# A change to a kernel

A Trainium2 kernel in Tile. Each change is traced through the code before it is run; then its result is given, and at the end why.

## The inputs

From the reference program:

~~~python
D_MODEL = 1024
BATCH = 1
SEQ = 512
DEPTH = 1
HG_HEADS = 4
HG_HEAD_K = 128
HG_HEAD_V = 128
HG_KEY = HG_HEADS * HG_HEAD_K
HG_VAL = HG_HEADS * HG_HEAD_V
GLA_HEADS = 4
GLA_HEAD_K = 64
GLA_HEAD_V = 128
GLA_KEY = GLA_HEADS * GLA_HEAD_K
GLA_VAL = GLA_HEADS * GLA_HEAD_V
GLA_GATE_RANK = 16
GLA_GATE_NORMALIZER = 16.0
MIX_WIDTH = HG_VAL + GLA_VAL
IN_SPLITS = (HG_KEY, HG_KEY, HG_VAL, HG_VAL, GLA_KEY, GLA_KEY, GLA_VAL, GLA_GATE_RANK, GLA_VAL)
IN_WIDTH = sum(IN_SPLITS)
CHUNK = 64
PEER_HEADS = 8
PEER_N_KEYS = 128
PEER_N_EXPERTS = PEER_N_KEYS * PEER_N_KEYS
PEER_QUERY_DIM = 256
PEER_HALF = PEER_QUERY_DIM // 2
PEER_TOPK = 16
PEER_BLOCK = 128
EPS = 1e-6
D_MIX = D_MODEL
HEAD_DIM = 64
RET_WIDTH = D_MIX // 2
SB_WIDTH = D_MIX - RET_WIDTH
N_RET_HEADS = RET_WIDTH // HEAD_DIM
N_SB_HEADS = SB_WIDTH // HEAD_DIM
RET_CHUNK = 128
SB_BLOCK = 128
ROPE_BASE = 10000.0
IN_COLS = 4 * RET_WIDTH + 3 * SB_WIDTH
N_KEYS = 128
N_EXPERTS = N_KEYS * N_KEYS
def setup_inputs(seed=0):
    out = dict(first_inputs(seed))
    for name, value in second_inputs(seed + 1).items():
        if name != "x":
            out[name + "_2"] = value
    return out
def setup_inputs(seed=0):
    import zlib
    import numpy as np
    out = dict(_drawn_inputs(seed))
    spreads = {}
    factors = {'hg_lower_logits': 3.486,
     'hg_norm_g': 2.736,
     'sb_q_gain_2': 2.977,
     'sb_k_gain_2': 3.081,
     'gla_norm_g': 3.164,
     'norm2_g': 2.691}
    for name, (base, spread) in spreads.items():
        noise = np.random.default_rng([zlib.crc32(name.encode()), seed]).standard_normal(out[name].shape)
        drawn = base * np.exp(spread * noise) if base else spread * noise
        out[name] = __import__('jax').numpy.asarray(drawn.astype(out[name].dtype))
    for name, factor in factors.items():
        out[name] = (out[name] * factor).astype(out[name].dtype)
    return out
~~~

## The kernel

This version passes the check below. Parts that the changes do not touch are left out, as marked.

~~~python
from contextlib import ExitStack
from itertools import zip_longest
import numpy as np
import concourse.bacc as bacc
import concourse.bass as bass
import concourse.tile as tile
from concourse import mybir
from concourse.bass_utils import run_bass_kernel_spmd
F32 = mybir.dt.float32
F32R = mybir.dt.float32r
BF16 = mybir.dt.bfloat16
I32 = mybir.dt.int32
# ... lines 13 to 18 left out
T = 512
NT = 4
D = 1024
NK = 8
EPS = 1e-6
NE = 128
SPANS = (64, 32, 16, 8, 4, 2, 1)
STAIR = ((0, 1, 16), (1, 1, 8), (2, 1, 5), (3, 1, 4), (4, 1, 3), (5, 3, 2), (8, 8, 1))
NCAND = sum(n * m for _, n, m in STAIR)
GRP = 2
NEARLY = 28
NHELD = 0
# ... lines 31 to 36 stand in the diff
YS = 2
YH = 1
LP0 = 4
OB = 5
SLAB = 32
RAW = 4
XB = 8
MP1 = 1
MP2 = 2
# ... lines 46 to 54 left out
SHP = 3
RP_ACT = (0, 512, 1024)
PICK_MM = (45, 30, 30) + 8 * (27,) + (54,)
QUAD_MM = 13
LAST_MM = 8
PK = 2
LAG = 3
# ... lines 62 to 67 stand in the diff
class K:
    def __init__(self, ctx, tc, a):
        self.tc, self.nc, self.a = tc, tc.nc, a
        nc = self.nc
        self.const = ctx.enter_context(tc.tile_pool(name="const", bufs=1))
        self.strm = ctx.enter_context(tc.tile_pool(name="strm", bufs=2))
        self.ps = ctx.enter_context(tc.tile_pool(name="ps", bufs=2, space=PSUM))
        self.dram = ctx.enter_context(tc.tile_pool(name="dram", bufs=1, space=DRAM))
# ... lines 76 to 83 left out
        self.XH = c.tile([128, NK, T], F32R, name="XH")
        self.XL = c.tile([128, NK, T], F32R, name="XL")
    def mm_tile(self, name, shape=(128, 512), tag="mm"):
        return self.ps.tile(list(shape), F32, name=name, tag=tag, bufs=4 if tag == "mm" else 2)
    def mm3(self, out, lH, lL, rH, rL, start, stop):
        mm = self.nc.tensor.matmul
        mm(out, lH, rH, start=start, stop=False)
        mm(out, lH, rL, start=False, stop=False)
        mm(out, lL, rH, start=False, stop=stop)
    def split(self, H, L, src, engine=None):
        self.nc.scalar.activation(H, src, AF.Copy)
        return (engine or self.nc.vector).tensor_tensor(L, src, H.bitcast(F32), op=ALU.subtract)
    def ln_exp(self):
        self.nc.scalar.preload_act_table_set("natural_log_exp_and_others")
    def rstd(self, pool, y, n, name, eps=EPS):
        nc, g = self.nc, y.shape[1]
# ... lines 100 to 105 left out
        else:
            e = eps if len(eps.shape) == 2 else r.rearrange("p (c h) -> p c h", c=eps.shape[1])
            nc.vector.scalar_tensor_tensor(e, e, 1.0 / n, eps, op0=ALU.mult, op1=ALU.add)
        nc.gpsimd.tensor_tensor(r, r, self.mhalf.to_broadcast([128, g]), op=ALU.pow)
# ... lines 110 to 116 left out
        self.nc.scalar.activation(junk, src, AF.Square, scale=1.0 / 32, accum_out=out)
    def turn(self, xn, t):
        nc, c = self.nc, slice(t * 128, (t + 1) * 128)
        for half in range(2):
# ... lines 121 to 125 left out
            H, L = (x[:, 4 * half:4 * half + 4, c] for x in (self.XH, self.XL))
            nc.scalar.activation(H, p, AF.Copy)
            nc.vector.tensor_tensor(L, p, H.bitcast(F32), op=ALU.subtract)
    def half_mean(self, pool, t, half):
        rs = pool.tile([128, 1], F32, name=f"rh{t}", tag="rrh", bufs=NT)
        j = pool.tile([128, D], F32, name="rsj", tag="rsj", bufs=1)
        self.square_mean(rs, j[:, :512], half)
        return rs
    def rms_rows(self, pool, t, row, gain, out=None, shift=None, known=None):
        nc = self.nc
        rs = pool.tile([128, 1], F32, name=f"rs{t}", tag="rrs", bufs=NT)
        j = pool.tile([128, D], F32, name="rsj", tag="rsj", bufs=1)
        o = 512 if known is not None else 0
        self.square_mean(rs, j[:, o:], row[:, o:])
        yield
        if known is None:
            nc.vector.tensor_scalar(rs, rs, EPS, None, op0=ALU.add)
        else:
            nc.vector.scalar_tensor_tensor(rs, rs, EPS, known, op0=ALU.add, op1=ALU.add)
        nc.gpsimd.tensor_tensor(rs, rs, self.mhalf, op=ALU.pow)
        if out is None:
            out = pool.tile([128, D], F32, name=f"xn{t}", tag="xn", bufs=NT)
        yield
        for c in HALVES:
            c = slice(*c)
            nc.vector.scalar_tensor_tensor(out[:, c], row[:, c], rs, gain[:, c], op0=ALU.mult, op1=ALU.mult)
            if shift is not None:
                (nc.gpsimd if t < SHP else nc.vector).tensor_tensor(out[:, c], out[:, c], shift[:, c], op=ALU.add)
        yield
        self.turn(out, t)
class Steps:
    def __init__(self, gens=()):
        self.waiting, self.live, self.ready = list(gens), [], 0
    def add(self, gen):
        self.waiting.append(gen)
    def step(self):
        if self.waiting:
            self.live.append(self.waiting.pop(0))
        going = [g for g in self.live[::-1] if next(g, g) is not g][::-1]
        self.ready += len(self.live) - len(going)
        self.live = going
    def until(self, n=NT):
        while self.ready < n:
            self.step()
# ... lines 170 to 176 stand in the diff
        n = self.at
        if n < len(self.srcs):
            self.raw[n] = self.K_.strm.tile([128, 1024], F32, name="sr", tag="raw", bufs=RAW)
            self.K_.nc.sync.dma_start(self.raw[n], self.srcs[n])
            self.at += 1
    def ready(self, n):
        K_, nc = self.K_, self.K_.nc
        while self.cut <= min(n, len(self.srcs) - 1):
# ... lines 185 to 190 stand in the diff
            (nc.gpsimd if self.on_pool(self.cut) else nc.vector).tensor_tensor(L, raw, H.bitcast(F32), op=ALU.subtract)
            self.part[self.cut] = H, L
# ... lines 193 to 199 stand in the diff
        self.items, self.at, self.gen = [], 0, None
    def add(self, gen, gate=lambda: True):
        self.items.append((gen, gate))
    def step(self):
        while self.at < len(self.items) and self.items[self.at][1]():
            if next(self.items[self.at][0], self) is not self:
                return True
            self.at += 1
        return False
    def run(self, count):
        for _ in range(count):
            if not self.step():
                return
    def need(self, item):
        while self.at <= item and self.step():
            pass
    def wait(self, item):
        self.need(item)
        while self.at <= item:
            yield
            self.need(item)
def weave(chains, filler, per, lag):
    live = []
    while chains or live:
        if chains and (not live or len(live) == 1 and live[0][1] >= lag):
            live.append([chains.pop(0), 0])
        for c in list(live):
            if next(c[0], c) is c:
# ... lines 228 to 230 left out
def columns(K_, ws, n, done):
    H, L = ws.take(n)
    p = K_.mm_tile("pc", tag="u")
    for k in range(NK):
        s = slice(k * 128, (k + 1) * 128)
        for i, (w, x) in enumerate(((H, K_.XH), (H, K_.XL), (L, K_.XH))):
            K_.nc.tensor.matmul(p, w[:, s], x[:, k, :], start=k == 0 and i == 0, stop=k == NK - 1 and i == 2)
            yield
    done(p)
def token_rows(K_, ws, n, XH, XL, tags, done, between=iter(()), steps=None, tail=False, order=range(NK)):
    outs = [K_.mm_tile(f"tr{t}", tag=tags[t]) for t in range(NT)]
    def part(u, t, w):
        for j in range(2):
            n, k = 2 * u + j, order[2 * u + j]
            s, c = slice(t * 128, (t + 1) * 128), slice(j * 512, (j + 1) * 512)
            K_.mm3(outs[t], XH[:, k, s], XL[:, k, s], w[0][:, c], w[1][:, c], n == 0, n == NK - 1)
        if u == 3:
            done(t, outs[t])
    for pair, together in ((0, steps is not None), (2, tail)):
        if together:
            w = [ws.take(n + pair), ws.take(n + pair + 1, False)]
            for t in range(NT):
                if steps:
                    steps.until(t + 1)
                for i in range(2):
                    part(pair + i, t, w[i])
            next(between, None)
        else:
            for u in (pair, pair + 1):
                w = ws.take(n + u)
                for t in range(NT):
                    part(u, t, w)
                next(between, None)
class Product:
    def __init__(self, K_, ws, n, XH, XL, order=range(NK)):
        self.K_, self.ws, self.n, self.XH, self.XL, self.order = K_, ws, n, XH, XL, order
# ... lines 267 to 278 left out
def gated_linear(K_, pool, q, k, lg, heads, vt, masks, ones, done, qz=None, through=None):
# ... lines 280 to 292 left out
        by = lambda x: x.rearrange("p (b t) -> p b t", t=2 * s)
# ... lines 294 to 309 left out
        for i, (r0, rn, _) in enumerate(heads):
            nc.scalar.activation(qz[r0:r0 + rn, i], q[r0:r0 + rn], AF.Copy)
    for _ in range(SY):
# ... lines 313 to 318 left out
    for _ in range(SZ):
# ... lines 320 to 327 left out
    S = []
    PT = [pool.tile([128, NT, 128], F32, name=f"PT{i}", tag=f"PT{i}", bufs=2) for i in range(nh)]
    for li, s in enumerate(levels):
# ... lines 331 to 342 left out
        for i, (r0, rn, _) in enumerate(heads):
            if s:
                p4 = p[:, i * 256:(i + 1) * 256].rearrange("p (c t) -> p c t", c=NT)
            else:
                p = K_.mm_tile("psc")
                for c in range(NT):
                    cs = slice(c * 128, (c + 1) * 128)
# ... lines 350 to 353 left out
            elif s == 64:
                nc.scalar.activation(PT[i][0:64, :, 64:128], p4[0:64], AF.Copy)
            elif s == 32:
# ... lines 357 to 359 left out
            else:
                odd = lambda x: x.rearrange("p c (b t) -> p c b t", t=2 * s)[:, :, :, s:]
                m = odd(masks[:, li:li + 1, :].to_broadcast([128, NT, 128]))
# ... lines 363 to 372 left out
        if li in (3, 4, 5):
# ... lines 374 to 376 left out
            S.append(pool.tile([128, vn], F32, name=f"S{c}", tag=f"S{c}", bufs=2))
# ... lines 378 to 385 left out
    for i, (r0, rn, vb) in enumerate(heads):
        po = K_.mm_tile("po", tag="acc")
        for c in range(NT):
            cs = slice(c * 128, (c + 1) * 128)
            nc.tensor.matmul(po[:, cs], PT[i][:, c], vt[c][:, vb * 128:(vb + 1) * 128], start=True, stop=c == 0)
            if c:
                nc.tensor.matmul(po[:, cs], qe[r0:r0 + rn, cs], S[c - 1][r0:r0 + rn, i * 128:(i + 1) * 128],
                                 start=False, stop=True)
        tails.append(done(i, po))
        next(tails[-1])
# ... lines 396 to 405 stand in the diff
    lgt = load("lgt", [128, 2, 4], a["hg_lower_logits"])
# ... lines 407 to 418 stand in the diff
    le = pool.tile([128, 2, 4], F32, name="le")
    nc.vector.tensor_tensor(le, lgt, lm[:, None, :].to_broadcast([128, 2, 4]), op=ALU.subtract)
    nc.scalar.activation(le, le, AF.Exp)
    ls = pool.tile([128, 4], F32, name="ls")
    nc.vector.tensor_tensor(ls, le[:, 0], le[:, 1], op=ALU.add)
    lb = pool.tile([128, 4], F32, name="lb")
# ... lines 425 to 429 left out
    hn = pool.tile([128, 2], F32, name="hn")
    nc.vector.tensor_scalar(hn, hng, 0.5, None, op0=ALU.mult)
    vg = [pool.tile([128, 512], F32, name=f"vg{t}") for t in range(NT)]
    tl = lambda name, bufs=2: pool.tile([128, T], F32, name=name, tag=name, bufs=bufs)
# ... lines 434 to 438 left out
    def low_rank():
        p = K_.mm_tile("plow", tag="u")
        for k in range(NK):
            K_.mm3(p[:16, :], wlh[:, k * 16:(k + 1) * 16], wll[:, k * 16:(k + 1) * 16],
                   K_.XH[:, k, :], K_.XL[:, k, :], k == 0, k == NK - 1)
        nc.scalar.activation(low, p[:16, :], AF.Copy)
    key2 = [pool.tile([128, 2, T], F32, name=f"key{i}", tag=f"key{i}") for i in range(2)]
    keys = [key2[hd // 2][:, hd % 2] for hd in range(4)]
    logs = [pool.tile([128, T], F32, name=f"log{hd}") for hd in range(6)]
    def forget(hd):
        def f(p):
            nc.scalar.activation(keys[hd], p, AF.Tanh, scale=0.5)
            nc.vector.tensor_scalar(keys[hd], keys[hd], om[:, hd:hd + 1], lb[:, hd:hd + 1], op0=ALU.mult, op1=ALU.add)
        return f
    with K_.tc.manual_schedule():
        token_rows(K_, ws, 4, K_.XH, K_.XL, ["acc", "acc", "mm", "mm"], v_done(vg))
        low_rank()
        ab = []
        for pr in range(2):
            pz = K_.mm_tile("pz")
            nc.tensor.matmul(pz, wgu[:, pr * 128:(pr + 1) * 128], low, start=True, stop=True)
            ab.append(tl("o"))
# ... lines 461 to 474 left out
    raw, gate = {}, {}
    def keep(key, scale=1.0):
# ... lines 477 to 534 left out
def by_halves(K_, ws, steps):
    w, out = [], [K_.mm_tile("qy") for _ in range(2)]
    for half in range(2):
# ... lines 538 to 541 left out
        for (H, L), p in zip(w, out):
            for k in range(NK):
                s = slice(k * 128, (k + 1) * 128)
                K_.mm3(p[:, c], H[:, s], L[:, s], K_.XH[:, k, c], K_.XL[:, k, c], k == 0, k == NK - 1)
            if half:
                ws.ready(ws.cut)
    return out
def top_k(K_, pool, ws, first, subk, TV, TI, side):
    nc = K_.nc
    def scores(hp, qT):
# ... lines 552 to 555 left out
        S = [sc[:, t * 128:(t + 1) * 128] for t in range(NT)]
        V, X = ([y[t][:, hp // 2, hp % 2, :] for t in range(NT)] for y in (TV, TI))
        rest = [pool.tile([128, 128], F32, name="rest", tag="rest", bufs=NT) for _ in range(NT)]
        for lo in (0, 8):
# ... lines 560 to 563 left out
            if lo == 0:
                for t in range(NT):
                    nc.vector.match_replace(rest[t], V[t][:, 0:8], S[t], -3.0e38)
                S = rest
    last = None
    for hp in range(16):
        if hp < len(first):
            p = first[hp]
        else:
            H, L = ws.take(hp)
            p = K_.mm_tile("qy")
            for k in range(NK):
                s = slice(k * 128, (k + 1) * 128)
                K_.mm3(p, H[:, s], L[:, s], K_.XH[:, k, :], K_.XL[:, k, :], k == 0, k == NK - 1)
        qT = pool.tile([128, T], F32, name="qT", tag="qT", bufs=2)
        nc.scalar.activation(qT, p, AF.Copy)
        if last:
            scores(hp - 1, last)
        if side:
            side(hp - 16, pool)
# ... lines 584 to 593 stand in the diff
    for src, dst in ((TV, cand), (TF, code)):
        o = 0
        for a0, n, m in STAIR:
            nc.vector.tensor_tensor(
                dst[:, :, o:o + n * m].rearrange("p h (n m) -> p h n m", m=m),
                src[:, :, 0, a0:a0 + n][:, :, :, None].to_broadcast([128, 8, n, m]),
                src[:, :, 1, 0:m][:, :, None, :].to_broadcast([128, 8, n, m]), op=ALU.add)
# ... lines 601 to 603 left out
    for h0 in (0, 4):
        heads = range(h0, h0 + 4)
        rest = [t([128, NCAND], f"rest{h % 4}") for h in heads]
# ... lines 607 to 619 left out
    nc.vector.tensor_copy(posf, pos.rearrange("p h k -> p (h k)"))
    g = t([128, 128], "g") if keep is None else keep[1]
    g3 = g.rearrange("p (h k) -> p h k", h=8)
    nc.vector.tensor_tensor(g3, best, best[:, :, 0:1].to_broadcast([128, 8, 16]), op=ALU.subtract)
    waiting = []
    def reduced():
        q, eq = waiting.pop(0)
# ... lines 627 to 644 stand in the diff
    nc.vector.tensor_tensor(g3, g3, sm[:, :, None].to_broadcast([128, 8, 16]), op=ALU.mult)
    if keep is not None:
        nc.vector.tensor_copy(keep[0], posf)
        return
    sel = t([128, 2, 128], "sel")
    i1, i2 = sel[:, 0], sel[:, 1]
# ... lines 651 to 660 left out
    out.append(idx)
class Gathered:
    def __init__(self, K_, pool, rows, hn, U, V):
        self.K_, self.rows, self.hn, self.U, self.V = K_, rows, hn, U, V
        t = lambda n, c, dt=F32: pool.tile([128, c], dt, name=n)
        self.ids, self.g, self.a = t("gid", 128, I32), t("gg", 128), t("ga", 128)
        self.n, self.queue = 0, []
    def fetch(self, upto):
        while self.n < min(256, upto):
            v, s = divmod(self.n, 128)
            r = self.rows.tile([128, D], F32, name="gr", tag="gr", bufs=5)
            self.K_.nc.gpsimd.indirect_dma_start(out=r, out_offset=None, in_=self.V if v else self.U,
                                                 in_offset=bass.IndirectOffsetOnAxis(ap=self.ids[:, s:s + 1], axis=0))
            self.queue.append((v, s, r))
            self.n += 1
    def use(self, upto):
        nc = self.K_.nc
        while self.queue and self.n - len(self.queue) < upto:
            v, s, r = self.queue.pop(0)
            w = self.a[:, s:s + 1]
            if not v:
                nc.vector.scalar_tensor_tensor(r, r, 1.0, self.hn, op0=ALU.mult, op1=ALU.mult, accum_out=w)
# ... lines 683 to 696 left out
        self.K_, self.ws, self.first, self.order, self.tile, self.done = K_, ws, first, order, tile, done
        self.mm = 0
    def run(self, count):
        K_, nc = self.K_, self.K_.nc
        for _ in range(count):
# ... lines 702 to 719 left out
def when():
    n = NE // GRP
    early = [p + FRONT for p in spread(NEARLY, n - FRONT)]
    return early, [p for p in range(n) if p not in early]
def in_order():
    return [g * GRP + j for part in when() for g in part for j in range(GRP)]
class Ahead:
    def __init__(self, K_, wq, sub, U, bufs):
        pool = lambda name: K_.tc.tile_pool(name=name, bufs=1, reuse_waits="tile", side="right")
        self.best, self.query = ExitStack(), ExitStack()
        tv = self.best.enter_context(pool("tv"))
        self.TV = [tv.tile([128, 8, 2, 16], F32, name=f"TV{t}") for t in range(NT)]
        self.TI = [tv.tile([128, 8, 2, 16], U32, name=f"TI{t}") for t in range(NT)]
        self.qp = self.query.enter_context(pool("qy"))
        self.subk = self.qp.tile([128, 16, 128], F32, name="subk")
        self.ws = Stream(K_, [wq[hp] for hp in range(16)] + [U[e] for e in in_order()],
                         lambda i: i >= LP0 and i < 16 + GRP * NEARLY and i % POOL_L == 0, self.qp, 2, bufs)
        K_.nc.sync.dma_start(self.subk, sub)
        self.ws.ready(1)
def peer(K_, ctx, hn, ah, first, V, UN, VN, side, end):
    nc, tc = K_.nc, K_.tc
    slabs = TD // SLAB
    gd = K_.dram.tile([slabs, 128, NE, SLAB], F32, name="gd", tag="gd", bufs=2)
    ad = K_.dram.tile([NE, 128, TD], F32, name="ad", tag="ad", bufs=2)
    inner = ExitStack()
    gp = ctx.enter_context(tc.tile_pool(name="gt", bufs=1, reuse_waits="tile"))
    pool = inner.enter_context(tc.tile_pool(name="pe", bufs=1, reuse_waits="tile"))
    n = NE // GRP
    early, late = when()
    held = [early[i] for i in spread(NHELD, NEARLY)]
    A = {}
    def a_tile(e):
        if e // GRP in held:
            return pool.tile([128, TD], F32, name=f"A{e}", tag=f"A{e}", bufs=1)
        return pool.tile([128, TD], F32, name="A", tag="A", bufs=GRP * (FRONT + 2))
    def done(e, t):
        p = e // GRP
        if p in early and p not in held:
            nc.sync.dma_start(ad[e], t)
        else:
            A[e] = t
    inw = Inward(K_, ah.ws, 16, in_order(), a_tile, done)
    gat = Gathered(K_, gp, pool, hn, UN, VN)
    TV, TI = ah.TV, ah.TI
    with ah.best as c1:
        with ah.query:
# ... lines 766 to 773 stand in the diff
        gat.fetch(2)
        for t in range(1, NT):
            idx, waiting, fresh_ = found[t - 1], [], []
            ahead = picks[t + 1] if t + 1 < NT else iter(())
            for q in range(32 + LAG):
                if q < 32:
                    o1 = tk.tile([128, 4, 128], F32, name="o1", tag="o1", bufs=OB)
                    o2 = tk.tile([128, 4, 128], F32, name="o2", tag="o2", bufs=OB)
                    x = slice(4 * q, 4 * q + 4)
                    for o, i in ((o1, 0), (o2, 1)):
                        nc.vector.tensor_tensor(o, K_.iota[:, None, :].to_broadcast([128, 4, 128]),
                                                idx[:, i, x][:, :, None].to_broadcast([128, 4, 128]), op=ALU.is_equal)
                    fresh_.append((o1, x))
                while len(fresh_) > MLAG or q >= 32 and fresh_:
                    o, y = fresh_.pop(0)
                    nc.gpsimd.tensor_tensor(o, o, idx[:, 2, y][:, :, None].to_broadcast([128, 4, 128]), op=ALU.mult)
                if q < 32:
                    waiting.append((o1, o2))
                    if q % DOT == DOT - 1:
                        gat.use(gat.n - 2)
                        gat.fetch(gat.n + 1)
                    if q % PK == 0:
                        next(ahead, None)
                    inw.run(QUAD_MM if t + 1 < NT else LAST_MM)
                if q < LAG:
                    continue
                r = q - LAG
                o1, o2 = waiting.pop(0)
                p = K_.mm_tile("pg")
                for i in range(4):
# ... lines 804 to 810 stand in the diff
                    for i in range(0, 128, 32):
                        nc.scalar.dma_start(gd[((t - 1) * 128 + 4 * r) // SLAB, :, i:i + 32], st[:, i:i + 32])
            for _ in ahead:
                pass
        inw.run(GRP * NEARLY * 24 - inw.mm)
    pv = inner.enter_context(tc.tile_pool(name="pv", bufs=1, reuse_waits="tile", side="right"))
    gat.acc, gat.acc2 = (pv.tile([128, D], F32, name=x) for x in ("gacc", "gacc2"))
    acc = [K_.mm_tile(f"acc{i}", tag="mm" if i < 4 else "acc") for i in range(6)]
    G, W, vraw, vpart = {}, {}, {}, {}
    def load_g(q):
        if q < NE // 4:
            G[q] = pv.tile([128, slabs, 4, SLAB], F32, name="G", tag="G", bufs=2)
            nc.sync.dma_start(G[q].rearrange("p s a t -> p s (a t)"),
                              gd[:, :, 4 * q:4 * q + 4, :].rearrange("s p a t -> p s (a t)"))
    def load_a(p):
        if p in early and p not in held:
            for e in range(p * GRP, (p + 1) * GRP):
                A[e] = a_tile(e)
                nc.sync.dma_start(A[e], ad[e])
    def load_v(i):
        if i < 2 * n:
            vraw[i] = pv.tile([128, GRP, 512], F32, name="vr", tag="vr", bufs=4)
            nc.sync.dma_start(vraw[i], V[i // 2, i % 2])
    def split_v(i):
        if i < 2 * n:
            vpart[i] = [pv.tile([128, GRP, 512], F32R, name=x, tag=x, bufs=3) for x in ("VH", "VL")]
            K_.split(*vpart[i], vraw.pop(i))
            load_v(i + 4)
    def weigh(p, j):
        e = p * GRP + j
        if e < NE:
            w = pv.tile([128, TD], F32, name="W", tag="W", bufs=2)
            W[e] = [pv.tile([128, TD], F32R, name=x, tag=x, bufs=3 * GRP) for x in ("WH", "WL")]
            nc.vector.tensor_tensor(w.rearrange("p (s t) -> p s t", s=slabs),
                                    A.pop(e).rearrange("p (s t) -> p s t", s=slabs), G[e // 4][:, :, e % 4, :], op=ALU.mult)
            K_.split(*W[e], w)
    fresh = lambda p: p in late
    inw.run(24 * GRP)
# ... lines 849 to 851 left out
    inw.run(24 * GRP)
# ... lines 853 to 860 left out
    def tile(kind):
        if kind == "row":
            return pool.tile([128, D], F32, name="gr", tag="gr", bufs=5)
        return pv.tile([128, GRP, 512], F32, name="vr", tag="vr", bufs=4).rearrange("p j c -> p (j c)")
    for p in range(n - 1):
# ... lines 866 to 891 left out
        if p == n - 3:
# ... lines 893 to 895 left out
            steps = Steps([end.rows(0, [gat.acc])])
# ... lines 897 to 908 left out
def ada_block(K_, b, raw, cs, mod):
    K_.nc.vector.scalar_tensor_tensor(raw, raw, 1.0, cs, op0=ALU.mult, op1=ALU.mult, accum_out=mod[:, b:b + 1])
# ... lines 911 to 935 left out
OUT_ORDER = (0, 1, 4, 5, 2, 6, 3, 7)
# ... lines 937 to 942 left out
BANKS = ((0, SPAN[:1]), (512, SPAN[1:3]), (1024, SPAN[3:]))
def mixer2(K_, stack, pool, rv, cos, sin, MH, ML, ws, out):
    nc, a, tc = K_.nc, K_.a, K_.tc
    def load(name, shape, src):
        t = pool.tile(shape, F32, name=name)
        nc.scalar.dma_start(t, src)
        return t
# ... lines 950 to 967 left out
    gates, raw, used = [], {}, set()
    def gate_done(p):
        gates.append(pool.tile([128, T], F32, name=f"gate{len(gates)}"))
# ... lines 971 to 1009 left out
    def keep(key, scale=1.0):
# ... lines 1011 to 1033 left out
        for I in range(NT):
# ... lines 1035 to 1044 left out
    def strict(P, at, op=ALU.is_gt):
        nc.gpsimd.affine_select(P[:, at:at + 128], P[:, at:at + 128], pattern=[[1, 128]], base=0,
                                channel_multiplier=-1, compare_op=op, fill=0.0)
    def retention(pr, rest):
# ... lines 1049 to 1059 left out
        for i in range(2):
            hd, r = 2 * pr + i, slice(64 * i, 64 * i + 64)
            P.append(tl(f"rP{i}", 1280, bufs=1))
            for out in scores(x[1], x[0], r, "acc"):
                lo, _, p = out[-1]
# ... lines 1065 to 1093 left out
    def stick_head(hd, W):
# ... lines 1095 to 1099 left out
        parts = lambda name, n: [tmp.tile([128, n], F32R, name=name + x, tag=name + x, bufs=1) for x in "HL"]
        Y, U = {}, {}
        W.append(e)
        for b in (2, 1, 0, None):
# ... lines 1104 to 1118 left out
            if b != 2:
                o = 2 if b == 1 else 1 if b == 0 else 0
                lo, _ = BANKS[o]
# ... lines 1122 to 1163 left out
        H, L = MH[:, 4 + pr, :], ML[:, 4 + pr, :]
        nc.scalar.activation(H, p, AF.Copy, scale=sg[:, 2:3])
        nc.vector.scalar_tensor_tensor(L, p, sg[:, 2:3], H.bitcast(F32), op0=ALU.mult, op1=ALU.subtract)
    def stick():
        live, W = [], None
        for n in range(4 * 8 + 12):
            if n < 32 and n % 4 == 0:
                W = W if n % 8 else []
                live.append(stick_head(n // 4, W))
            live = [g for g in live if next(g, g) is not g]
            yield
    def ret():
        tail, rest = iter(()), []
        for pr in range(4):
            for _ in retention(pr, rest):
                next(tail, None)
                yield
            yield from tail
            tail = rest.pop()
# ... lines 1183 to 1187 left out
def body(tc, a, out, stop=None):
    nc = tc.nc
    with ExitStack() as ctx:
        k = K(ctx, tc, a)
        c = k.const
        hd = k.dram.tile([NT, 128, D], F32, name="hd")
        x2 = k.dram.tile([NT, 128, D], F32, name="x2")
# ... lines 1195 to 1200 stand in the diff
        def gain_row(pool, src, name):
            g = pool.tile([128, D], F32, name=name)
            nc.scalar.dma_start(g, src.to_broadcast([128, D]))
            return g
        def row(o, n):
            nc.sync.dma_start(o, modd[8 * n:8 * n + 8, :].rearrange("(x b) p -> x (b p)", x=1).to_broadcast([128, D]))
            return o
        def values(dst):
            def f(t, p):
# ... lines 1210 to 1221 stand in the diff
                nc.sync.dma_start(xs[0], a["x"][0])
                g1 = gain_row(pool, a["norm1_g"], "g1")
                ws = Stream(k, [a["w1_mv"][i] for i in range(8)] + [a["w1_ct"][i] for i in first_order()]
                            + [a["w1_out"][i] for i in range(8)], lambda i: 2 < i < 29 and i % MP1 == 0, pool, 2, 4, 2)
                for t in range(1, NT):
# ... lines 1227 to 1232 stand in the diff
                next(norms[0])
                next(norms[0])
# ... lines 1235 to 1245 stand in the diff
            nc.scalar.dma_start(grow, a["c_grow"])
            gf = gain_row(ada, a["norm_f_g"], "gf")
# ... lines 1248 to 1254 stand in the diff
            h = [pool.tile([128, D], F32, name=f"h{t}") for t in range(NT)]
# ... lines 1256 to 1271 stand in the diff
            for t in range(NT):
                add(0)(t, prod.outs[t])
            ws.ready(33)
            ah = Ahead(k, a["peer_w_q"], a["peer_sub_keys"], a["peer_u"], 6)
            token_rows(k, ws, 32, MH, ML, ["acc", "acc", "mm", "mm"], add(1), tail=True)
            first = by_halves(k, ah.ws, steps)
# ... lines 1278 to 1284 stand in the diff
            if step == -15:
                nc.scalar.activation(cs, cs, AF.Silu)
            while summing:
                b, raw = summing.pop(0)
                nc.scalar.activation(raw, raw, AF.Copy, accum_out=mod[:, b:b + 1])
            while loaded:
                b, raw = loaded.pop(0)
                if step < 0 and b % 2:
                    nc.gpsimd.tensor_tensor(raw, raw, cs, op=ALU.mult)
# ... lines 1294 to 1305 stand in the diff
                    nc.vector.tensor_scalar(s, s, 1.0, None, op0=ALU.add)
                    nc.vector.tensor_tensor(s, s, ng[:, i], op=ALU.mult)
                p = k.mm_tile("mt", tag="u")
                nc.tensor.transpose(p[:48, :128], mod, k.ident)
                m = wide(pool)
                nc.scalar.activation(m[:48, :128], p[:48, :128], AF.Copy)
                nc.sync.dma_start(modd, m[:48, :128])
                row(cs, 1)
                sh.append(row(wide(pool), 0))
        class Between:
            def start(self, tile):
                self.tile, self.h, self.out = tile, [], []
                for t in range(NT):
# ... lines 1319 to 1325 stand in the diff
            def rows(self, t, parts):
                h, n = self.h[t], D // len(parts)
                for i, p in enumerate(parts):
                    s = h[:, i * n:(i + 1) * n]
                    nc.vector.tensor_tensor(s, s, p, op=ALU.add)
                yield
# ... lines 1332 to 1338 stand in the diff
                nc.vector.tensor_scalar(v[:, 0:1], v[:, 0:1], EPS, None, op0=ALU.add)
                nc.vector.scalar_tensor_tensor(v[:, 1:2], v[:, 0:1], EPS, v[:, 1:2], op0=ALU.mult, op1=ALU.add)
# ... lines 1341 to 1347 stand in the diff
                k.turn(h, t)
                self.out.append((t, hg, v))
            def close(self, steps):
                self.first = []
                token_rows(k, self.ws, 0, k.XH, k.XL, ["mm"] * 4, lambda *p: self.first.append(p), steps=steps)
                for t, hg, v in self.out:
                    nc.scalar.activation(hg, hg, AF.Copy, scale=v[:, 0:1])
                    nc.sync.dma_start(x2[t], hg)
        end = Between()
        peer(k, c2, hn, ah, first, a["peer_v"], a["peer_u_rows"], a["peer_v_rows"], side, end)
        c2.close()
# ... lines 1359 to 1362 left out
        ws = end.ws
        c2 = ExitStack()
        with ExitStack() as c1:
            mp = pool_of(c1, "mp2")
            MH = mp.tile([128, NK, T], F32R, name="MH")
            ML = mp.tile([128, NK, T], F32R, name="ML")
            cos, sin = mp.tile([128, T], F32, name="cos"), mp.tile([128, T], F32, name="sin")
            rv = [mp.tile([128, 512], F32, name=f"rv{t}") for t in range(NT)]
            for t, p in end.first:
                by = lambda x: x.rearrange("p (h d) -> p h d", h=8)
                nc.vector.tensor_tensor(by(rv[t]), by(p), grow[:, t, :, None].to_broadcast([128, 8, 64]), op=ALU.mult)
            ms.close()
            with ExitStack() as c3:
                pool = pool_of(c3, "mx2")
                prod = Product(k, ws, 28, MH, ML, OUT_ORDER)
                mixer2(k, c3, pool, rv, cos, sin, MH, ML, ws, prod)
            ms.enter_context(tc.manual_schedule())
            pool = pool_of(c1, "po2")
            h = [pool.tile([128, D], F32, name=f"h{t}") for t in range(NT)]
            hn = pool_of(c2, "gt2", side="right").tile([128, D], F32, name="ghn")
# ... lines 1383 to 1389 stand in the diff
                    m = pool.tile([128, 512], F32, name="m", tag="m", bufs=2)
# ... lines 1391 to 1400 stand in the diff
            for t in range(NT):
                add(0)(t, prod.outs[t])
            ws.ready(33)
            ah = Ahead(k, a["peer_w_query_2"], a["peer_sub_keys_2"], a["peer_down_2"], 4)
            token_rows(k, ws, 32, MH, ML, ["acc", "acc", "mm", "mm"], add(1), tail=True, order=OUT_ORDER)
            first = by_halves(k, ah.ws, steps)
            for t in range(NT):
                nc.sync.dma_start(x3[t], h[t])
        class Last:
            def start(self, tile):
                self.tile, self.h = tile, []
                for t in range(NT):
                    self.h.append(tile("row"))
                    nc.sync.dma_start(self.h[t], x3[t])
                self.gate = row(tile("row"), 5)
            def ahead(self):
                pass
            def rows(self, t, parts):
                y, n = self.tile("wide"), D // len(parts)
# ... lines 1420 to 1427 left out
            def close(self, steps):
                steps.until()
        peer(k, c2, hn, ah, first, a["peer_up_2"], a["peer_down_rows"], a["peer_up_rows"], None, Last())
        c2.close()
        ms.close()
def pack_ct(w):
    n = w.shape[1] // 128
    return np.ascontiguousarray(w.reshape(NK, 128, n, 128).transpose(2, 1, 0, 3)).reshape(n, 128, 1024)
def pack_mv(w):
    m = w.shape[1] // 512
    return np.ascontiguousarray(w.reshape(4, 2, 128, m, 512).transpose(3, 0, 2, 1, 4)).reshape(m * 4, 128, 1024)
def pack_keys(k):
    return np.ascontiguousarray(k.reshape(16, 128, 128).transpose(2, 0, 1))
def pack_u(u):
    return np.ascontiguousarray(u.reshape(NE, 128, NK, 128).transpose(0, 3, 2, 1)).reshape(NE, 128, 1024)
# ... lines 1443 to 1457 left out
def arrays_of(inp):
# ... lines 1459 to 1462 left out
    hq, hf, hi, hg, gq, gk, gv, gl, gg = (w[:, o[i]:o[i + 1]] for i in range(9))
# ... lines 1464 to 1514 left out
~~~

## The check

Each version is built for the chip and then run in the instruction-level simulator with its race detector on. The run must end, and the outputs must be finite and agree with the reference within bounds. A version can fail by a data race, a semaphore race, a deadlock, NaN or inf, wrong values, a read of memory that it has not written, or a refusal by the build. The simulator fills memory that was never written with NaN and refuses most reads of bytes that still belong to an earlier tile. Tile gives a tile its slot at its first write; tiles of one tag take their slots in the order in which the code first writes them, while other ready work may be reordered; a deadlock over slots is found when the kernel is built.

## Change 1, to the kernel above

~~~diff
--- before.py
+++ after.py
@@ -31,6 +31,14 @@
 FRONT = 4
 MLAG = 1
 QY = 1
+EB = 4
+DEF = 0
+UNT = 3
+LP2 = 4
+HGP = (0, 1, 2)
+ADA = (8, 7, 7)
+ADA0 = 0
+SHB = (0,)
 HALVES = ((0, 512), (512, 1024))
 S1 = 2
 YR = 2
@@ -62,6 +70,7 @@
 DOT = 2
 POOL_L = 1
 POOL_EQ = 9
+PQ0 = 0
 GEND = 6
 VD = 2
 TD = T - 128
@@ -170,7 +179,7 @@
 class Stream:
     def __init__(self, K_, srcs, on_pool=lambda n: False, own=None, count=0, bufs=0, start=RAW):
         self.K_, self.srcs, self.on_pool, self.own, self.count, self.own_bufs = K_, srcs, on_pool, own, count, bufs
-        self.raw, self.part, self.at, self.cut = {}, {}, 0, 0
+        self.raw, self.part, self.at, self.cut, self.until = {}, {}, 0, 0, 0
         while self.at < min(start, len(srcs)):
             self.load()
     def load(self):
@@ -185,6 +194,8 @@
             raw = self.raw.pop(self.cut)
             if self.cut < self.count:
                 H, L = (self.own.tile([128, 1024], F32R, name=f"u{i}", tag="aw", bufs=self.own_bufs) for i in "HL")
+            elif self.cut < self.until and self.cut % 3 == 2:
+                H, L = (self.more.tile([128, 1024], F32R, name=f"u{i}", tag=f"m{i}", bufs=1) for i in "HL")
             else:
                 H, L = (K_.strm.tile([128, 1024], F32R, name=f"u{i}", tag=f"s{i}", bufs=2) for i in "HL")
             nc.scalar.activation(H, raw, AF.Copy)
@@ -193,7 +204,7 @@
             self.cut += 1
             self.load()
     def take(self, n, ahead=True):
-        self.ready(n + ahead)
+        self.ready(n + ahead + (ahead and n + 2 < self.until))
         return self.part.pop(n)
 class Filler:
     def __init__(self):
@@ -396,10 +407,10 @@
     while tails:
         yield
         tails = [g for g in tails if next(g, g) is not g]
-def mixer1(K_, pool, vh, MH, ML, ws, out):
+def mixer1(K_, keep_, pool, vh, MH, ML, ws, out):
     nc, a = K_.nc, K_.a
     def load(name, shape, src, dt=F32):
-        t = pool.tile(shape, dt, name=name)
+        t = keep_.tile(shape, dt, name=name)
         nc.scalar.dma_start(t, src)
         return t
     masks = load("masks", [128, 6, 128], a["c_levels"])
@@ -407,12 +418,11 @@
     hng = load("hng", [128, 2], a["mix_norm_g"])
     wgu = load("wgu", [16, 256], a["gla_w_gate_up"])
     bg = load("bg", [128, 2], a["gla_b_gate"])
-    wlow = pool.tile([128, T], F32, name="o", tag="o", bufs=2)[:, :NK * 16]
-    nc.scalar.dma_start(wlow, a["w_low"])
-    ones = pool.tile([128, 128], F32, name="ones")
+    wlow = load("wlow", [128, NK * 16], a["w_low"])
+    ones = keep_.tile([128, 128], F32, name="ones")
     nc.gpsimd.memset(ones, 1.0)
-    wlh = pool.tile([128, NK * 16], F32R, name="wlh")
-    wll = pool.tile([128, NK * 16], F32R, name="wll")
+    wlh = keep_.tile([128, NK * 16], F32R, name="wlh")
+    wll = keep_.tile([128, NK * 16], F32R, name="wll")
     K_.split(wlh, wll, wlow)
     lm = pool.tile([128, 4], F32, name="lm")
     nc.vector.tensor_tensor(lm, lgt[:, 0], lgt[:, 1], op=ALU.max)
@@ -584,10 +594,21 @@
         last = qT
     yield
     scores(15, last)
-def pick(K_, pool, TV, TI, out, keep=None, x=""):
+def carved(tile):
+    at = [0]
+    def part(shape, name, dt=F32):
+        n = int(np.prod(shape[1:]))
+        p = tile[:, at[0]:at[0] + n]
+        at[0] += n
+        if dt != F32:
+            p = p.bitcast(dt)
+        axes = "abc"[:len(shape) - 1]
+        return p.rearrange(f"p ({' '.join(axes)}) -> p {' '.join(axes)}", **dict(zip(axes, shape[1:])))
+    return part
+def pick(K_, pool, TV, TI, out, keep=None, space=None):
     nc = K_.nc
-    t = lambda shape, n, dt=F32, bufs=1: pool.tile(shape, dt, name=n, tag="pk_" + n + x, bufs=bufs)
-    TF = t([128, 8, 2, 16], "TF")
+    t = space or (lambda shape, n, dt=F32: pool.tile(shape, dt, name=n, tag="pk_" + n, bufs=1))
+    TF = TI.bitcast(F32)
     nc.vector.tensor_copy(TF, TI)
     nc.vector.tensor_scalar(TF[:, :, 0, :], TF[:, :, 0, :], 128.0, None, op0=ALU.mult)
     cand, code = t([128, 8, NCAND], "cand"), t([128, 8, NCAND], "code")
@@ -627,18 +648,21 @@
         nc.vector.tensor_reduce(posf[:, q * 16:(q + 1) * 16], eq, axis=AX.X, op=ALU.add)
     for q in range(8):
         s = slice(q * 16, (q + 1) * 16)
-        eq = pool.tile([128, 16, NCAND], F32, name="eq", tag="eq", bufs=3)
+        eq = pool.tile([128, 16, NCAND], F32, name="eq", tag="eq", bufs=EB)
         nc.vector.tensor_tensor(eq, posf[:, s][:, :, None].to_broadcast([128, 16, NCAND]),
                                 K_.iota[:, None, :NCAND].to_broadcast([128, 16, NCAND]), op=ALU.is_equal)
-        (nc.gpsimd if q % POOL_EQ == 0 else nc.vector).tensor_tensor(eq, eq, code[:, q:q + 1, :].to_broadcast([128, 16, NCAND]), op=ALU.mult)
-        if waiting:
+        (nc.gpsimd if q % POOL_EQ == PQ0 else nc.vector).tensor_tensor(eq, eq, code[:, q:q + 1, :].to_broadcast([128, 16, NCAND]), op=ALU.mult)
+        while len(waiting) > max(DEF, 0):
             reduced()
         waiting.append((q, eq))
+        if DEF < 0:
+            reduced()
         if q == 3:
             nc.scalar.activation(g, g, AF.Exp)
         if q % QY == QY - 1:
             yield
-    reduced()
+    while waiting:
+        reduced()
     sm = t([128, 8], "sm")
     nc.vector.tensor_reduce(sm, g3, axis=AX.X, op=ALU.add)
     nc.vector.reciprocal(sm, sm)
@@ -766,8 +790,10 @@
             for _ in top_k(K_, ah.qp, ah.ws, first, ah.subk, TV, TI, side):
                 inw.run(24)
         tk = c1.enter_context(tc.tile_pool(name="tk", bufs=1, reuse_waits="tile", side="right"))
+        ah.ws.more, ah.ws.until = tk, 16 + GRP * NEARLY - UNT
         found = []
-        picks = [pick(K_, tk, TV[0], TI[0], None, (gat.ids, gat.g), "0")]
+        staged = lambda: tk.tile([128, 128, SLAB], F32, name="st", tag="st", bufs=2)
+        picks = [pick(K_, tk, TV[0], TI[0], None, (gat.ids, gat.g), carved(staged().rearrange("p i t -> p (i t)")))]
         picks += [pick(K_, tk, TV[t], TI[t], found) for t in range(1, NT)]
         for i, _ in enumerate(zip_longest(*picks[:2])):
             inw.run(PICK_MM[min(i, len(PICK_MM) - 1)])
@@ -804,7 +830,7 @@
                     nc.tensor.matmul(p[:, i * 128:(i + 1) * 128], o2[:, i], o1[:, i], start=True, stop=True)
                 y = 4 * r % SLAB
                 if y == 0:
-                    st = tk.tile([128, 128, SLAB], F32, name="st", tag="st", bufs=2)
+                    st = staged()
                 nc.scalar.activation(st[:, :, y:y + 4].rearrange("p i t -> p t i"),
                                      p.rearrange("p (t i) -> p t i", t=4), AF.Copy)
                 if y == SLAB - 4:
@@ -1195,6 +1221,8 @@
         x3 = k.dram.tile([NT, 128, D], F32, name="x3")
         grow = c.tile([128, NT, 8], F32, name="grow")
         modd = k.dram.tile([48, 128], F32, name="modd")
+        mod = c.tile([128, 48], F32, name="mod")
+        left = list(range(48))
         ms=ExitStack(); ms.enter_context(tc.manual_schedule())
         def pool_of(stack, name, **kw):
             return stack.enter_context(tc.tile_pool(name=name, bufs=1, reuse_waits="tile", **kw))
@@ -1210,12 +1238,35 @@
                 nc.scalar.activation(dst[t], p, AF.Copy)
             return f
         junk = lambda pool: pool.tile([128, D], F32, name="rsj", tag="rsj", bufs=1)
+        def early_ada(pool):
+            cs = pool.tile([128, D], F32, name="cs2")
+            nc.sync.dma_start(cs, a["c"].to_broadcast([128, D]))
+            th = pool.tile([128, D], F32, name="th", tag="rsj", bufs=1)
+            raw = []
+            def load(n):
+                for _ in range(n):
+                    b = left.pop(0)
+                    raw.append((b, pool.tile([128, D], F32, name="ar", tag="ar", bufs=max(ADA))))
+                    nc.sync.dma_start(raw[-1][1], a["ada_w"][b])
+            load(ADA[0])
+            yield
+            nc.scalar.activation(th, cs, AF.Tanh, scale=0.5)
+            nc.vector.scalar_tensor_tensor(cs, th, 1.0, cs, op0=ALU.add, op1=ALU.mult)
+            for n in ADA[1:] + (0,):
+                now, raw = raw, []
+                for b, r in now:
+                    ada_block(k, b, r, cs, mod)
+                load(n)
+                yield
+            nc.vector.tensor_scalar(mod[:, :sum(ADA)], mod[:, :sum(ADA)], 0.5, None, op0=ALU.mult)
         c2 = ExitStack()
         with ExitStack() as c1:
             mp = pool_of(c1, "mp1")
             MH = mp.tile([128, NK, T], F32R, name="MH")
             ML = mp.tile([128, NK, T], F32R, name="ML")
             vh = [mp.tile([128, 512], F32, name=f"vh{t}") for t in range(NT)]
+            cm = ExitStack()
+            mc = pool_of(cm, "mc")
             with ExitStack() as c0:
                 pool = pool_of(c0, "nm1")
                 xs = [pool.tile([128, D], F32, name=f"x{t}") for t in range(NT)]
@@ -1227,6 +1278,9 @@
                     nc.sync.dma_start(xs[t], a["x"][t])
                     if t < NT - 1:
                         ws.load()
+                early = early_ada(pool)
+                if ADA0:
+                    next(early)
                 norms = [k.rms_rows(pool, t, xs[t], g1) for t in range(NT)]
                 next(norms[0])
                 ws.ready(0)
@@ -1235,11 +1289,14 @@
                 ws.ready(1)
                 for _ in range(S1):
                     next(norms[1])
-                token_rows(k, ws, 0, k.XH, k.XL, ["mm"] * 4, values(vh), steps=Steps(norms))
+                token_rows(k, ws, 0, k.XH, k.XL, ["mm"] * 4, values(vh), early, Steps(norms))
+                for _ in early:
+                    pass
             ms.close()
             with tc.tile_pool(name="mx1", bufs=1, reuse_waits="tile") as pool:
                 prod = Product(k, ws, 28, MH, ML)
-                mixer1(k, pool, vh, MH, ML, ws, prod)
+                mixer1(k, mc, pool, vh, MH, ML, ws, prod)
+            cm.close()
             ms.enter_context(tc.manual_schedule())
             ada = pool_of(c2, "ada", side="right")
             hn = ada.tile([128, D], F32, name="ghn")
@@ -1248,7 +1305,6 @@
             cs = gain_row(ada, a["c"], "cs")
             ab = ada.tile([128, 48], F32, name="ab")
             nc.scalar.dma_start(ab, a["ada_b"])
-            mod = ada.tile([128, 48], F32, name="mod")
             ng = ada.tile([128, 2, NK], F32, name="ng")
             nc.scalar.dma_start(ng, a["norm_gain_2"])
             pool = pool_of(c1, "po1")
@@ -1256,16 +1312,14 @@
             for t in range(NT):
                 nc.sync.dma_start(h[t], a["x"][t])
             g2 = gain_row(pool, a["norm2_g"], "g2")
-            steps, known = Steps(), []
+            steps = Steps()
             def add(half):
                 def f(t, p):
                     s = h[t][:, half * 512:(half + 1) * 512]
                     nc.vector.tensor_tensor(s, s, p, op=ALU.add)
                     if half:
-                        steps.add(k.rms_rows(pool, t, h[t], g2, hn if t == 0 else None, None, known[t]))
+                        steps.add(k.rms_rows(pool, t, h[t], g2, hn if t == 0 else None, None, k.half_mean(pool, t, h[t][:, :512])))
                         steps.step()
-                    else:
-                        known.append(k.half_mean(pool, t, s))
                 return f
             for _ in prod.parts([3]):
                 pass
@@ -1278,7 +1332,7 @@
             for t in range(NT):
                 nc.sync.dma_start(hd[t], h[t])
         sh = []
-        loaded, left = [], list(range(48))
+        loaded = []
         wide = lambda pool, bufs=2: pool.tile([128, D], F32, name="aw", tag="aw", bufs=bufs)
         summing = []
         def side(step, pool):
@@ -1294,12 +1348,12 @@
                     summing.append((b, raw))
                 else:
                     ada_block(k, b, raw, cs, mod)
-            if -15 <= step < -2 or step >= 0:
+            if -15 <= step < -2:
                 for b in left[:2]:
-                    raw = wide(pool, 6 if step < 0 else 2)
+                    raw = wide(pool, 6)
                     nc.sync.dma_start(raw, a["ada_w"][b])
                     loaded.append((left.pop(0), raw))
-            if step == 27:
+            if step == 3:
                 nc.vector.tensor_tensor(mod, mod, ab, op=ALU.add)
                 for i in range(2):
                     s = mod[:, 24 * i + 8:24 * i + 16]
@@ -1319,7 +1373,7 @@
                     self.h.append(tile("row"))
                     nc.sync.dma_start(self.h[t], hd[t])
                 self.ws = Stream(k, [a["w2_mv"][i] for i in range(16)] + [a["w2_ct"][i] for i in second_order()]
-                                 + [a["w2_out"][i] for i in range(8)], lambda i: i < 29 and i != 2 and i % MP2 == 0)
+                                 + [a["w2_out"][i] for i in range(8)], lambda i: LP2 < i < 29 and i % MP2 == 0)
                 self.junk = tile("row")
             def ahead(self):
                 self.ws.ready(1)
@@ -1332,7 +1386,7 @@
                 v = ada.tile([128, 2], F32, name="v", tag="v", bufs=NT)
                 k.square_mean(v[:, 0:1], self.junk, h)
                 hg = self.tile("wide")
-                (nc.vector if t == NT - 1 else nc.gpsimd).tensor_tensor(hg, h, gf, op=ALU.mult)
+                (nc.gpsimd if t in HGP else nc.vector).tensor_tensor(hg, h, gf, op=ALU.mult)
                 yield
                 k.square_mean(v[:, 1:2], self.junk, hg)
                 yield
@@ -1341,7 +1395,7 @@
                 nc.gpsimd.tensor_tensor(v, v, k.mhalf.to_broadcast([128, 2]), op=ALU.pow)
                 yield
                 nc.vector.scalar_tensor_tensor(h, hg, v[:, 1:2], cs, op0=ALU.mult, op1=ALU.mult)
-                (nc.gpsimd if t == 0 else nc.vector).tensor_tensor(h, h, sh[0], op=ALU.add)
+                (nc.gpsimd if t in SHB else nc.vector).tensor_tensor(h, h, sh[0], op=ALU.add)
                 yield
                 if t == 0:
                     yield
@@ -1383,7 +1437,7 @@
             for t in range(NT):
                 nc.sync.dma_start(h[t], x2[t])
             g1, shift, scale = (row(pool.tile([128, D], F32, name=f"row{i}"), i) for i in (2, 3, 4))
-            steps, known = Steps(), []
+            steps = Steps()
             def add(half):
                 def f(t, p):
                     c_ = slice(half * 512, (half + 1) * 512)
@@ -1391,10 +1445,8 @@
                     nc.vector.tensor_tensor(m, p, g1[:, c_], op=ALU.mult)
                     (nc.vector if half else nc.gpsimd).tensor_tensor(h[t][:, c_], h[t][:, c_], m, op=ALU.add)
                     if half:
-                        steps.add(k.rms_rows(pool, t, h[t], scale, hn if t == 0 else None, shift, known[t]))
+                        steps.add(k.rms_rows(pool, t, h[t], scale, hn if t == 0 else None, shift, k.half_mean(pool, t, h[t][:, :512])))
                         steps.step()
-                    else:
-                        known.append(k.half_mean(pool, t, h[t][:, c_]))
                 return f
             for _ in prod.parts([3]):
                 pass
~~~

### Trace

1. The hunks, in order.
- Constants `EB=4, DEF=0, UNT=3, LP2=4, HGP, ADA=(8,7,7), ADA0=0, SHB, PQ0=0`.
- `Stream`: field `until`; a third H/L pair, tags `m{i}`, `bufs=1`, in `self.more`; `take` cuts one further ahead.
- `mixer1`: loads, `ones`, `wlh`, `wll`, `wlow` move to `keep_`.
- `carved`: slices of one tile; `pick` converts `TI` in place; `eq` gets 4 slots; the `reduced` loop is rewritten.
- `peer`: `more = tk`; pick 0 is carved from a tile of tag `st`.
- `body`: `mod` moves to `const`; `early_ada` (tags `rsj`, `ar`) fills columns 0..21; pool `mc`; `half_mean` moves; `side` ranges change; engine choices `LP2`, `HGP`, `SHB`.

2. `early_ada`, tag `rsj`, one slot. `th` is created at the first `next` and written at the second. With `steps` given and `tail=False`, `token_rows` calls `next(between)` after pair 0, after u=2 and after u=3. Pair 0 runs `steps.until(4)` at t=3, so all four norms have written their `j` before the first `next`. `th` is the last writer of the tag, and its one reader is the following `scalar_tensor_tensor`. No cycle.

3. Tag `ar`, 8 slots. Next 1 loads blocks 0..7. Next 2 consumes 0..7 and loads 8..14. Next 3 consumes those and loads 15..21. The closing `for _ in early` consumes 15..21, loads 0 blocks, then scales. `now, raw = raw, []` rebinds the variable that `load` closes over, so `load` appends to the new list. Every `ada_block` read is written before the DMA that reuses its slot.

4. Values. `(th + 1) * cs` with `th = tanh(0.5c)` is 2·silu(c). The line `mod[:, :sum(ADA)] * 0.5` halves columns 0..21, exactly those written early. Tanh on ScalarE, DVE on SBUF operands: legal.

5. Does `side` fill columns 22..47? `left` holds 26. Steps -15..-3 are 13 steps of 2, so 26. The last pair is consumed at step -2, and any `summing` entry drains at -1. `step == 3` needs positive steps from `peer`; the old code used `step >= 0` and 27, and the calling lines are left out. All 48 columns are written before `mod + ab`. From step 0 on, `wide` has only two users, `m` and `sh[0]`, with `bufs=2`. `row(cs, 1)` overwrites `cs` after its last reader at step -2.

6. Second `peer` call: `left` is empty but `side` is None, so nothing reads it.

7. Stream tags. `until = 16 + 56 - 3 = 69`, set after `top_k`. `for _ in top_k` has one `yield`, so `inw.run(24)` took source 16 and cut 17, both on tag `s`. Question: with two cuts of lookahead, are three pairs enough?
- take(17) → ready(19): 18, 19 on `s`. 18 takes the slot of 16, already used. 19 needs the slot of 17, whose matmuls are written after this call. The split of 19 runs on ScalarE and GpSimd and waits for 17's matmuls, which need only the parts of 17 and a PSUM slot.
- take(18) → 20 on `m`. take(19) → 21 on `s`, live 19, 20(m), 21. take(20) → 22, live 20(m), 21, 22. take(21) → 23(m), and 20 is done. The pattern fits from here.
- take(66): 68 < 69 → ready(68), on `m`. take(67): ready(68), nothing new. take(68) → 69 on `s`.

8. The transition at take(17) under `manual_schedule`. ScalarE order: evacuation of 16, H18, H19, then evacuation of 17. H19 waits for 17's matmuls. Those wait for a PSUM slot freed by the readers of an earlier tile, provided these are written before the take. The body of `Inward.run` is left out. With two slots per tag, the slot for 17 is that of a tile two back, whose readers were written earlier, so the wait resolves without any instruction behind H19. `L` of 19 goes to GpSimd since `POOL_L = 1`. It costs a stall, not a cycle.

9. Lifetime of `m` tiles in `tk`. The last is 68; `inw.run(GRP * NEARLY * 24 - inw.mm)` covers sources 16..71 inside the `with`, so 68 is consumed before `tk` closes. Sources from 69 on use `s`.

10. `TF = TI.bitcast(F32)`; `tensor_copy(TF, TI)` converts u32 to f32 over identical addresses, element for element. The Trainium skill page "VectorE: DVE Perf Modes" warns of partial overlap in two-port mode; here each port reads and writes the same element, so nothing is overwritten before it is read. Indices are below 128 and convert exactly. Each `TI[t]` goes to one `pick` only, and `top_k` has finished writing it. The printed lines show no later reader of raw `TI`.

11. Carved space. The tile has 128·32 = 4096 floats per partition. `NCAND = 16+8+5+4+3+6+8 = 50`. `cand`, `code` take 400 each; `rest` is carved eight times at 50, 400; `best`, `pos` about 128 each; `sm` 8; `posf` up to 128. The printed total stays under 1700. `part` accepts `shape, name, dt`; the printed calls pass no `bufs`, and the new lambda drops it too. Slices are disjoint, offsets count 4-byte elements, and a U32 bitcast keeps size. For shape `[128, 8]` the pattern is `p (a) -> p a`, valid.

12. Tag `st`, two slots. The carved tile is first written during `zip_longest(*picks[:2])`, which exhausts pick 0 through `tensor_copy(keep[0], posf)`. The first staged tile (t=1, r=0) takes slot 2; the second (r=8) needs slot 1, whose readers all precede it. Unwritten bytes of the carved tile are never read by the printed lines.

13. `reduced` loop, `DEF = 0`: `while len(waiting) > 0` drains before the append, as the old `if waiting` did; the final loop reduces q=7. Two picks interleaved hold at most 2 each, 4 slots, which `EB` supplies.

14. `half_mean` moved: it now writes `rh` and its `j` before the generator starts, reading `h[t][:, :512]`, which `add(0)` finished. Tag `rrh` has 4 slots for 4 tiles. The `rsj` tiles are written in turn and have no reader.

15. Space. `nm1` gains `cs2` 4 KiB and `ar` 32 KiB, and `mc` a few KiB moved from `mx1`. `tk` gains 8 KiB for `m` and 3200 B for `eq`, and sheds the `"0"` tags and `TF`, about 7.5 KiB. The totals cannot be formed from the printed lines. `mc` opens before `nm1` and closes after `mx1`, properly nested. The moved engine choices are SBUF-only `tensor_tensor` ops, legal on both engines.

16. Weighing. No printed line leads to a fault. The open risks are SBUF room in `nm1` and `tk`, and the stall at take(17). The riskiest new access is the in-place conversion of `TI`, closed by source and destination being the same elements in `tensor_copy(TF, TI)`. The forecast is a pass.

Verdict before the run: it passes the check (chance of passing: 66 in 100).

### Result

The version passed the check.

## Why change 1 passed

A near version deadlocked:

~~~text
DeadlockException: Deadlock detected!
Tile eq_4243 (needed by I-4244, InstTensorTensor from kernel.py::639) is waiting for a slot of tag 'eq' (without tag= or offset=, a tile's tag is its name) of pool 'tk' (bufs=2); all of that tag's slots are held by eq_4196, eq_4203.
If the tiles on a line above must be live at the same time, raise bufs= for their tag or give some of them another tag.
  line 1546, in kernel: with tile.TileContext(nc) as tc:
~~~

From that version to this one (the hunks that bear on the fault; 4 others are left out):

~~~diff
--- before.py
+++ after.py
@@ -32,6 +32,7 @@
 MLAG = 1
 QY = 1
-EB = 2
-UNT = 1
+EB = 4
+DEF = 0
+UNT = 3
 LP2 = 4
 HGP = (0, 1, 2)
@@ -639,13 +652,16 @@
         nc.vector.tensor_tensor(eq, posf[:, s][:, :, None].to_broadcast([128, 16, NCAND]),
                                 K_.iota[:, None, :NCAND].to_broadcast([128, 16, NCAND]), op=ALU.is_equal)
-        (nc.gpsimd if q % POOL_EQ == 0 else nc.vector).tensor_tensor(eq, eq, code[:, q:q + 1, :].to_broadcast([128, 16, NCAND]), op=ALU.mult)
-        if waiting:
+        (nc.gpsimd if q % POOL_EQ == PQ0 else nc.vector).tensor_tensor(eq, eq, code[:, q:q + 1, :].to_broadcast([128, 16, NCAND]), op=ALU.mult)
+        while len(waiting) > max(DEF, 0):
             reduced()
         waiting.append((q, eq))
+        if DEF < 0:
+            reduced()
         if q == 3:
             nc.scalar.activation(g, g, AF.Exp)
         if q % QY == QY - 1:
             yield
-    reduced()
+    while waiting:
+        reduced()
     sm = t([128, 8], "sm")
     nc.vector.tensor_reduce(sm, g3, axis=AX.X, op=ALU.add)
~~~

The place where the near version failed was the slot count of tag `eq` in pool `tk`. In `pick`, each trip writes a new `eq` first and only afterwards calls `reduced()` on the previous one. With `QY = 1` the generator yields after every q with one unreduced `eq` left in `waiting`. `zip_longest(*picks[:2])` alternates two picks, so after the first round both hold one tile each. The next `is_equal` write needs a third slot before the `tensor_reduce` that would free one.

The near version had `EB = 2`. Its message names a `tensor_tensor`, I-4244, that needs eq_4243 while both slots are held by eq_4196 and eq_4203. These are likely the waiting tiles of the two picks; the message does not name the picks. The freeing reduce is written after that write, on the same VectorE queue, under `manual_schedule`, so the wait never resolves. The deadlock was found while building, so no program was produced.

The rule comes from the code and the message: `bufs` must cover the tiles live at once, here two waiting plus one being written, three. The passing kernel had `bufs=3`. This version has `EB = 4`, and `DEF = 0` keeps the `while` loop at one waiting tile per pick. `EB = 3` with this change is not run.

On a chip. No chip run of this version is shown, and a pass in the simulator leaves that open.

The trace in hindsight. Step 13 decided it: `EB` covers the `eq` tiles live across two interleaved picks.

The "4 slots" of step 13 is an upper bound, not the need: the picks alternate at yields holding one each, so the peak is three, which agrees with the passing `bufs=3`. Step 15 is right that tiles move from `mx1` to `mc` and that `mc` opens before `nm1`, but it leaves out that `mc` so takes room in that phase too.

Steps 5, 8 and 11 rested on left-out lines: the positive `side` steps, `Inward.run`, and the middle of `pick`. The result settles SBUF room in `nm1` and `tk` and the take(17) wait, which are matters of the build, and, in the simulator only, the in-place `TI` conversion.

To carry over. When a change alters `bufs` of a tag used by interleaved generators, count the tiles each generator holds across its `yield`, and add the one written before the older tile's last reader. Where that reader stands behind the write on the same queue under `manual_schedule`, the sum is the least slot count that builds.
